# A change to a kernel

A Trainium2 kernel in Tile. Each change is traced through the code before it is run; then its result is given, and at the end why.

## The inputs

From the reference program:

~~~python
D_MODEL = 1024
BATCH = 1
SEQ = 512
DEPTH = 2
MOBA_HEAD_DIM = 128
MOBA_HEADS = D_MODEL // (2 * MOBA_HEAD_DIM)
MOBA_BLOCK = 256
MOBA_TOPK = 3
MOBA_QBLOCK = 32
GLA_DV = 128
GLA_HEADS = D_MODEL // (2 * GLA_DV)
GLA_DK = GLA_DV // 2
GLA_GATE_RANK = 16
GLA_GATE_NORM = 16.0
GLA_CHUNK = 64
GDN_DK = 128
GDN_DV = 128
GDN_HEADS = D_MODEL // GDN_DV
GDN_CONV = 4
GDN_CHUNK = 64
RPE_BUCKETS = 32
RPE_MAX_DIST = 2048
N_EXPERTS = 64
TOP_K = 6
N_GROUPS = 8
TOPK_GROUPS = 4
D_EXPERT = 256
D_SHARED = 256
ROUTED_SCALE = 2.5
MOE_BLOCK = 128
DEEPNORM_ALPHA = float((2 * DEPTH) ** 0.25)
DEEPNORM_BETA = float((8 * DEPTH) ** -0.25)
LN_EPS = 1e-5
NORM_EPS = 1e-6
N_EVEN = (DEPTH + 1) // 2
N_ODD = DEPTH // 2
MOBA_W = MOBA_HEADS * MOBA_HEAD_DIM
GLA_QK_W = GLA_HEADS * GLA_DK
GLA_V_W = GLA_HEADS * GLA_DV
EVEN_SPLITS = (MOBA_W, MOBA_W, MOBA_W, GLA_QK_W, GLA_QK_W, GLA_V_W, GLA_V_W, GLA_GATE_RANK)
EVEN_IN = sum(EVEN_SPLITS)
EVEN_MIX = MOBA_W + GLA_V_W
~~~

The reference program's inputs, by name, type and shape:

~~~text
x: float32 [1, 512, 1024]
c: float32 [1, 1024]
rpe_bias: float32 [32, 4]
ada_w: float32 [2, 1024, 6144]
ada_b: float32 [2, 6144]
ln_mix_g: float32 [2, 1024]
ln_mix_b: float32 [2, 1024]
ln_ffn_g: float32 [2, 1024]
ln_ffn_b: float32 [2, 1024]
ev_w_in: float32 [1, 1024, 3088]
ev_gk_w2: float32 [1, 16, 256]
ev_gk_b: float32 [1, 256]
ev_norm: float32 [1, 128]
ev_w_out: float32 [1, 1024, 1024]
od_w_in: float32 [1, 1024, 4112]
od_conv_w: float32 [1, 4, 3072]
od_a_log: float32 [1, 8]
od_dt_bias: float32 [1, 8]
od_norm: float32 [1, 128]
od_w_out: float32 [1, 1024, 1024]
moe_router_w: float32 [2, 1024, 64]
moe_router_b: float32 [2, 64]
moe_w_gate: float32 [2, 64, 1024, 256]
moe_w_up: float32 [2, 64, 1024, 256]
moe_w_down: float32 [2, 64, 256, 1024]
sh_w_gate: float32 [2, 1024, 256]
sh_w_up: float32 [2, 1024, 256]
sh_w_down: float32 [2, 256, 1024]
~~~

## The kernel

This version passes the check below. Parts that the changes do not touch are left out, as marked.

~~~python
import math
from contextlib import ExitStack
import numpy as np
import concourse.bass as bass
import concourse.tile as tile
from concourse import mybir
from concourse.bass import ds
F32 = mybir.dt.float32
FR = mybir.dt.float32r
BF = mybir.dt.bfloat16
I32 = mybir.dt.int32
AF = mybir.ActivationFunctionType
OP = mybir.AluOpType
PSUM = bass.MemoryType.PSUM
P = 128
D = 1024
KT = 8
S = 512
TT = 4
HD = 128
E = 64
# ... lines 22 to 33 stand in the diff
NORM_EPS = 1e-6
BIG = 1e30
TOP = 3e38
NT4 = 15
OOB = 4096.0
ALONE = SINGLE + FULL
def blocks():
    alone = [((k, 0, P),) for k in range(ALONE)]
    pairs, k = [], ALONE
    for n, w in WIDTHS:
        pairs += [((k + 2 * j, 0, w), (k + 2 * j + 1, w, P - w)) for j in range(n)]
        k += 2 * n
    out = alone[:SINGLE]
    for j, a in enumerate(alone[SINGLE:] + [None]):
        m = len(pairs) // (FULL + 1)
        out += pairs[j * m:(j + 1) * m] + [a] if a else pairs[j * m:]
    return out
BLOCKS = blocks()
SPE = (mybir.EngineType.SP,)
def const_array():
    i = np.arange(P)
    r, c = i[:, None], i[None, :]
    same = (r // 64) == (c // 64)
    cols = {
        "ident": r == c,
        "ones": np.ones((P, P)),
        "upper": r <= c,
        "lower": r > c,
        "supper": r < c,
        "u64": (r <= c) & same,
        "u64s": ((r <= c) & same) / 16.0,
        "l64s": ((r > c) & same) / 16.0,
        "mask_up": np.where(c >= r, 0.0, -BIG),
        "mask_lo": np.where(c < r, 0.0, BIG),
        "flip": r + c == P - 1,
        "iota": np.broadcast_to(c, (P, P)),
        "id16": (r % 16) == np.arange(16)[None, :],
        "mask32": ((r % 32) < 16) & (np.arange(32)[None, :] >= 16),
        "half0": (r % 32) < 16,
        "half1": (r % 32) >= 16,
        "part": np.broadcast_to(r, (P, 1)),
        "tile": np.broadcast_to(np.arange(TT) - 32.0, (P, TT)),
    }
    dist = np.arange(640) - 128
    d = np.maximum(dist, 0)
    large = 16 + np.floor(np.log(np.maximum(d, 16) / 16.0) / math.log(128.0) * 16 + 1e-9).astype(int)
    bucket = np.where(d < 16, d, np.minimum(large, 31))
    onehot = np.zeros((P, 640))
    onehot[bucket[dist >= 0], np.nonzero(dist >= 0)[0]] = 1.0
    onehot[32, dist < 0] = 1.0
    cols["onehot"] = onehot[:, ::-1]
    at, parts, n = {}, [], 0
    for k, v in cols.items():
        at[k] = (n, n + v.shape[1])
        n += v.shape[1]
        parts.append(np.asarray(v, np.float32))
    return np.ascontiguousarray(np.concatenate(parts, 1)), at
def side(*parts):
    live = [[s[0] if s else 0.0, 1.0 / n, k, g] for k, (g, n, *s) in enumerate(parts)]
    while live:
        p = min(live)
        if next(p[3], live) is live:
            live.remove(p)
        else:
            yield
        p[0] += p[1]
def merge(*parts):
    for _ in side(*parts):
        pass
class Kernel:
    def __init__(self, ctx, tc, d, tap=None, upto=99):
        self.ctx, self.tc, self.nc, self.d = ctx, tc, tc.nc, d
        self.tap = tap or (lambda *a: None)
        self.upto = upto
    def pool(self, name, bufs=1, ctx=None, **kw):
        return (ctx or self.ctx).enter_context(self.tc.tile_pool(name=name, bufs=bufs, reuse_waits="tile", **kw))
    def setup(self):
        nc, d = self.nc, self.d
        self.cp = self.pool("const")
        self.small = self.pool("small")
        self.ring = self.pool("ring")
        self.ws = self.pool("ws")
        self.x4 = self.pool("x4")
        self.ps = self.pool("ps", space=PSUM)
        self.fill_on = False
        _, at = const_array()
        n = at["onehot"][0]
        self.call = self.cp.tile([P, n], F32, name="call")
        c8 = self.cp.tile([P, KT], F32, name="c8")
        nc.scalar.dma_start(c8, d["c"].rearrange("b (p k) -> p (b k)", k=KT))
        nc.scalar.dma_start(self.call, d["consts"][:, :n])
        self.c = {k: self.call[:, a:b] for k, (a, b) in at.items() if b <= n}
        self.ident = self.c["ident"]
        self.cact = self.cp.tile([P, KT], F32, name="cact")
        nc.scalar.activation(self.cact, c8, AF.Silu)
        self.mhalf = self.cp.tile([P, 16], F32, name="mhalf")
        nc.vector.memset(self.mhalf, -0.5)
        self.lncol = self.cp.tile([P, 4, 2, KT], F32, name="lncol")
        self.abcol = self.cp.tile([P, 2, 6, KT], F32, name="abcol")
        self.mod = self.cp.tile([P, 2, 6, KT], F32, name="mod")
    def columns(self):
# ... lines 135 to 143 left out
        for k, n in enumerate(("ln_mix_g", "ln_mix_b", "ln_ffn_g", "ln_ffn_b")):
# ... lines 145 to 153 left out
        return self.ps.tile([P, n], dt, tag=tag, name="ps_" + tag, bufs=self.PB[tag])
# ... lines 155 to 158 left out
        return self.ring.tile([P, 2048], F32, tag="w", name="wslot", bufs=self.NRING)
# ... lines 160 to 164 left out
    def split(self, v, eng=None):
        nc = self.nc
        _, k, n = v.shape
        hi = self.ws.tile([P, k, n], FR, tag="whi", name="whi", bufs=2, padded_shape=[P, k, 2048 // k])
        lo = self.ws.tile([P, k, n], FR, tag="wlo", name="wlo", bufs=2, padded_shape=[P, k, 2048 // k])
# ... lines 170 to 172 left out
    def mm3(self, out, pairs):
        n = len(pairs)
        for i, ((ah, al), (bh, bl)) in enumerate(pairs):
# ... lines 176 to 183 left out
    def ada_slabs(self, l, g, pool, ends, slot=None, acc=None):
# ... lines 185 to 218 left out
    def rows_here(self, new, which, l):
        t = []
        for k in range(2):
            t.append(new("lnrow"))
            self.row(t[k], self.lncol[:, 2 * which + k, l, :])
        return t
    def rows_next(self, new, which, l, nxt):
# ... lines 226 to 233 left out
        for k in range(2):
            t.append(new("lnrow"))
# ... lines 236 to 279 left out
    def out_project(self, mixed, w_out, grow, xsrc, fill):
# ... lines 281 to 285 left out
        for t in range(TT):
# ... lines 287 to 289 left out
            self.x.append(x)
        for q in (0, 1, 2):
            ws = [self.split(self.slab(w_out, 256 * (q + k), 256)) for k in range(1 + q // 2)]
            fill()
            for t in range(TT):
                for k, w in enumerate(ws):
                    cs = slice(256 * (q + k), 256 * (q + k) + 256)
                    pt = self.ptile("mm")
# ... lines 298 to 301 left out
    def new_mixed(self):
        return [self.x4.tile([P, D], F32, tag="x", name="mixed", bufs=TT) for _ in range(TT)]
    def mixer0(self, hT, t4, fill):
# ... lines 305 to 316 left out
                pt = self.ptile("mm")
# ... lines 318 to 365 left out
                pt = self.ptile("mm")
# ... lines 367 to 372 left out
                pt = self.ptile("mm")
# ... lines 374 to 381 left out
        def gla():
            qe, ke, kn, eb = G["qe"], G["ke"], G["kn"], G["eb"]
            Sst = [new("Sst", [P, 8, P]) for _ in range(2)]
# ... lines 385 to 437 left out
                    pt = self.ptile("mm")
# ... lines 439 to 442 left out
        def biases():
# ... lines 444 to 447 left out
            tab = new("tab", [P, 1024])
            onehot = new("onehot", [P, 640])
            nc.scalar.dma_start(onehot, d["consts"][:, -640:])
            for a, b in ((0, 512), (512, 640)):
                pt = self.ptile("sm")
                nc.tensor.matmul(pt[:4, :b - a], rb, onehot[:33, a:b], start=True, stop=True)
                nc.vector.tensor_copy(tab[:4, a:b], pt[:4, :b - a])
            nc.scalar.dma_start(tabd, tab[:4, :640])
# ... lines 456 to 490 left out
        gv = [new("gv", [P, TT, 256]) for _ in range(2)]
# ... lines 492 to 495 left out
        next(gg)
# ... lines 497 to 507 left out
            pt = self.ptile("mm")
# ... lines 509 to 531 left out
        pt = self.ptile("mm")
# ... lines 533 to 556 left out
    def mixer1(self, hT, t4, st, gate, onorm, cr, hp):
# ... lines 558 to 566 left out
        pt = self.ptile("mm")
# ... lines 568 to 592 left out
        for k, n in enumerate(("upper", "lower", "ones")):
# ... lines 594 to 653 left out
                pt = self.ptile("mm")
# ... lines 655 to 658 left out
    def gdn_n(self, G, p):
# ... lines 660 to 666 left out
        for i, x in enumerate((kr, qr)):
# ... lines 668 to 683 left out
        for i, n in enumerate(("beta", "bg", "egl")):
# ... lines 685 to 690 left out
        for j in range(2):
# ... lines 692 to 704 left out
            dec.append((er, dt, dn))
# ... lines 706 to 718 left out
            pK, pQ = self.ptile("mm"), self.ptile("mm")
# ... lines 720 to 741 left out
            pt = self.ptile("mm")
# ... lines 743 to 757 left out
        M = 8
# ... lines 759 to 783 left out
        A, M, (T, V, Y) = p["A"], 8, p["inv"]
# ... lines 785 to 884 left out
    def route(self, l, hT, wp, M, w):
# ... lines 886 to 890 left out
        pt = self.ptile("mm")
# ... lines 892 to 938 left out
        place, placeb = self.places(M, wp)
# ... lines 940 to 946 left out
        ps = self.ptile("tr")
# ... lines 948 to 977 left out
    def share(self, M):
        nc = self.nc
        cnt, posm, k = M["count"], M["posm"], ALONE
        over = M["pool"].tile([P, TT, max(m for m, _ in WIDTHS)], F32, name="over")
# ... lines 982 to 992 left out
    def places(self, M, wp):
# ... lines 994 to 1002 left out
        nc.vector.tensor_scalar(key[:, :SINGLE], iota[:, :SINGLE], -1.0, 2048.0, op0=OP.mult, op1=OP.add)
# ... lines 1004 to 1019 left out
        nc.vector.tensor_copy(M["order"], pe[:1, :E])
# ... lines 1021 to 1026 left out
        ex, oh, nb = w[:L, :2 * E], w[:L, 2 * E:5 * E].rearrange("p (k e) -> p k e", e=E), w[:E, 5 * E:5 * E + 4]
# ... lines 1028 to 1052 left out
    def slots_of(self, M, pos, vals, places):
        nc, ohs = self.nc, []
        for j in places:
            oh = self.tab.tile([P, TT, P], BF, tag="oh", name="oh", bufs=2)
            for t in range(TT):
                nc.vector.tensor_scalar(oh[:, t], self.c["iota"], pos[:, t, j:j + 1], None, op0=OP.is_equal)
            ohs.append(oh)
# ... lines 1060 to 1062 left out
        for j, oh in zip(places, ohs):
            for t in range(TT):
                nc.tensor.matmul(o, oh[:, t], vals[:, t, j], start=(j == places[0] and t == 0),
                                 stop=(j == places[-1] and t == TT - 1))
        s = self.tab.tile([P, 5], F32, tag="sv", name="sv", bufs=2)
        nc.vector.tensor_copy(s, o)
        t1 = self.tab.tile([P, 3], F32, tag="t1", name="t1", bufs=8)
        idx = self.tab.tile([P, 1], I32, tag="idx", name="idx", bufs=8)
        a, wt, tok = t1[:, 0:1], t1[:, 1:2], t1[:, 2:3]
        nc.vector.scalar_tensor_tensor(a, s[:, 1:2], 128.0, s[:, 0:1], op0=OP.mult, op1=OP.add)
        nc.vector.tensor_scalar(idx, a, OOB, None, op0=OP.add)
        nc.vector.tensor_scalar(tok, a, OOB, None, op0=OP.add)
        nc.vector.tensor_scalar(wt, s[:, 2:3], s[:, 3:4], s[:, 4:5], op0=OP.add, op1=OP.add)
        yield idx, wt, tok
    def gather(self, M, idx, w, tok):
        xg = M["xg"][M["n"] % len(M["xg"])]
        M["n"] += 1
        self.nc.gpsimd.indirect_dma_start(out=xg, out_offset=None, in_=M["hd"],
                                          in_offset=bass.IndirectOffsetOnAxis(ap=idx, axis=0),
                                          bounds_check=S - 1, oob_is_err=False)
        return {"xg": xg, "wt": w, "tok": tok}
    def weight(self, M, l, e, j, slot=None):
        src, k = self.d[("moe_w_gate", "moe_w_up", "moe_w_down")[j]], (KT, KT, 2)[j]
        src = src[l, e] if isinstance(e, int) else src[l, ds(e, 1)].rearrange("o a b -> (o a) b")
        v = (self.eslot(M) if slot is None else slot).rearrange("p (k c) -> p k c", k=k)
        self.nc.sync.dma_start(v, src.rearrange("(p k) c -> p k c", k=k))
        return v
    def turn(self, M, G):
        nc = self.nc
        xT = G["xT"] = M["pool"].tile([P, KT, P], F32, tag="xT", name="xT", bufs=2)
        xv = G["xg"].rearrange("p (c k) -> p k c", k=KT)
        for g in range(2):
            pt = self.ptile("tr")
            for k in range(4):
                nc.tensor.transpose(pt[:, k * P:(k + 1) * P], xv[:, 4 * g + k, :], self.ident)
            nc.scalar.activation(xT[:, 4 * g:4 * g + 4], pt.rearrange("p (k c) -> p k c", k=4), AF.Copy)
    def widen(self, M, G):
        nc, xT = self.nc, G["xT"]
        pg = self.ptile("mm")
        h = G["h"] = M["pool"].tile([P, FE], F32, tag="hh", name="hh", bufs=2)
        for j in range(2):
            cs = slice(FE * j, FE * j + FE)
            for i in range(KT):
                for a, n, w in G["w"]:
                    nc.tensor.matmul(pg[a:a + n, cs], xT[:, i, a:a + n], w[j][:, i], start=(i == 0), stop=(i == KT - 1))
            if j == 0:
                nc.scalar.activation(h, pg[:, cs], AF.Silu)
                yield
            else:
                nc.vector.scalar_tensor_tensor(h, h, G["wt"], pg[:, cs], op0=OP.mult, op1=OP.mult)
    def turn_back(self, M, G):
        nc = self.nc
        pt = self.ptile("sm")
        hv = G["h"].rearrange("p (c k) -> p k c", k=2)
        for k in range(2):
            nc.tensor.transpose(pt[:, k * P:(k + 1) * P], hv[:, k, :], self.ident)
        G["hT"] = M["pool"].tile([P, 2, P], F32, tag="hT", name="hT", bufs=2)
        nc.vector.tensor_copy(G["hT"].rearrange("p k c -> p (k c)"), pt[:, :2 * P])
    def narrow(self, M, G):
        nc, hT, pool = self.nc, G["hT"], M["pool"]
        if "y" not in G:
            G["y"] = [pool.tile([P, D], FR, tag=n, name=n, bufs=2) for n in ("yh", "yl")]
            G["oh"] = pool.tile([P, TT, P], FR, tag="ohs", name="ohs", bufs=2)
        (yh, yl), oh = G["y"], G["oh"]
        for h in range(2):
            py = self.ptile("mm")
            cs = slice(512 * h, 512 * h + 512)
            for k in range(2):
                for a, n, w in G["w"]:
                    nc.tensor.matmul(py[a:a + n], hT[:, k, a:a + n], w[2][:, k, cs], start=(k == 0), stop=(k == 1))
            y = self.wk("y")
            nc.vector.tensor_mul(y, py, M["grow"][:, cs])
            nc.scalar.activation(yh[:, cs], y, AF.Copy)
            nc.vector.tensor_sub(yl[:, cs], y, yh[:, cs].bitcast(F32))
        for t in range(TT):
            nc.vector.tensor_scalar(oh[:, t], self.c["iota"], G["tok"], float(-P * t), op0=OP.subtract, op1=OP.is_equal)
    def combine(self, Gs, t, h):
        nc, cs = self.nc, slice(512 * h, 512 * h + 512)
        po = self.ptile("tr")
        for i, G in enumerate(Gs):
            for k, y in enumerate(G["y"]):
# ... lines 1144 to 1158 stand in the diff
        parts = [self.wk("sh") for _ in range(2)]
        def gate(t):
            pt = self.ptile("mm")
            self.project(pt[:, :FE], hT, t, wg)
            hh = wp.tile([P, FE], F32, tag="shh", name="shh", bufs=2)
            nc.scalar.activation(hh, pt[:, :FE], AF.Silu)
            return hh
        def up(t, hh):
            pt = self.ptile("mm")
            self.project(pt[:, :FE], hT, t, wu)
            nc.vector.tensor_mul(hh, hh, pt[:, :FE])
            pt = self.ptile("tr")
            hv = hh.rearrange("p (c k) -> p k c", k=2)
            for k in range(2):
                nc.tensor.transpose(pt[:, k * P:(k + 1) * P], hv[:, k, :], self.ident)
            nc.vector.tensor_copy(parts[t // 2][:, 256 * (t % 2):256 * (t % 2) + 256], pt[:, :256])
        for t in range(0, TT, 2):
            for u in [(t + k, gate(t + k)) for k in range(2)]:
                up(*u)
        return [p[:, 256 * k:256 * k + 256].rearrange("p (k c) -> p k c", k=2) for p in parts for k in range(2)]
    def shared_end(self, t, h, parts, wd):
        nc = self.nc
        cs = slice(512 * h, 512 * h + 512)
        py = self.ptile("mm")
        for k in range(2):
            nc.tensor.matmul(py, parts[t][:, k], wd[:, k, cs], start=(k == 0), stop=(k == 1))
        nc.vector.tensor_add(self.x[t][:, cs], py, self.x[t][:, cs])
    def moe_in(self, l, new, rows, here):
        nc, tc = self.nc, self.tc
        M = self.M = {"hd": tc.dram_tile([S, D], F32, name=f"hd{l}"), "n": 0}
        hT = self.new_hT()
        for t in range(TT):
            h = new("h")
            mv = self.ln_stats(self.x[t])
            self.ln_next(self.x[t], mv, rows, h)
            self.ln_shift(mv)
            self.ln_here(self.x[t], mv, here, nc.gpsimd, nc.gpsimd)
            self.tap(f"x1_{l}_{t}", self.x[t])
            nc.gpsimd.tensor_scalar(self.x[t], self.x[t], ALPHA, 0.0, op0=OP.mult, op1=OP.add)
            nc.scalar.dma_start(M["hd"][t * P:(t + 1) * P], h)
            self.put_hT(hT, t, h)
        return hT
    def moe(self, l, hT, nxt, pre=None):
        nc, pool, M = self.nc, self.tab, self.M
        M["posm"] = pool.tile([P, TT, E], F32, tag="posm", name="posm")
        tb = M["tb"] = pool.tile([P, 2 * D], BF, tag="tb", name="tb")
        n = TT * E
        M["vals"] = tb[:, :5 * n].rearrange("p (t e c) -> p t e c", t=TT, e=E)
        M["mb"] = tb[:, 6 * n:7 * n].rearrange("p (t e) -> p t e", t=TT)
        M["base"] = tb[:, 7 * n:7 * n + 2 * LANES].bitcast(F32)
        lists = pool.tile([P, 2 * E + LANES + 2], F32, tag="lists", name="lists")
        M["count"] = lists[:, E + LANES + 2:]
        M["order"], M["list"] = lists[0:1, :E].bitcast(I32), lists[0:1, E:E + LANES + 1].bitcast(I32)
        M["cnt"] = lists[:E, E + LANES + 1:E + LANES + 2]
        grow = M["grow"] = pool.tile([P, D], F32, tag="grow", name="grow")
        wd = M["wd"] = pool.tile([P, 2, D], F32, tag="wd", name="wd")
        M["xg"] = [pool.tile([P, D], F32, name=f"xg{k}") for k in range(NXG)]
        for t in M["xg"]:
            nc.gpsimd.memset(t, 0.0)
        W, G, at, nsl = [], [], [], [0]
        NB = len(BLOCKS)
        def slots():
            if nsl[0] < NB:
                g = self.slots_of(M, M["posm"], M["vals"], [x[0] for x in BLOCKS[nsl[0]]])
                nsl[0] += 1
                yield next(g)
                at.append(next(g))
            yield
        def ahead():
            if at:
                G.append(self.gather(M, *at.pop(0)))
        def fetch():
            if len(W) == NB:
                return
            b = BLOCKS[len(W)]
            es = [i if i < SINGLE else nc.values_load(
                M["order"][:, i:i + 1], engines=SPE, min_val=0, max_val=E - 1,
                skip_runtime_bounds_check_because="the places are a permutation of the experts") for i, _, _ in b]
            w = [[self.weight(M, l, e, j) for e in es] for j in range(3)]
            W.append([(a, n, [w[j][k] for j in range(3)]) for k, (_, a, n) in enumerate(b)])
        with ExitStack() as es:
            wp = M["pool"] = self.pool(f"moe{l}", ctx=es)
            self.row(grow, self.mod[:, l, 5])
            wr = self.split(self.slab(self.d["moe_router_w"][l], 0, E))
            ws = [self.slab(self.d[n][l], 0, FE) for n in ("sh_w_gate", "sh_w_up")]
            self.route(l, hT, wp, M, wr)
            for b in range(SINGLE):
# ... lines 1246 to 1253 stand in the diff
            parts = self.shared(l, hT, wp, ws)
            self.tap(f"posm{l}", M["posm"])
        self.hes.close()
        with ExitStack() as es:
            M["pool"] = self.pool(f"exp{l}", ctx=es)
            todo, units = [], []
            for _ in range(NXG - SINGLE):
                merge((slots(), 2))
                ahead()
            merge((slots(), 2))
            for b in range(NB + 1):
                up, sl = None, slots()
                next(sl)
                if b < NB:
                    fetch()
                    if b == 0:
                        self.turn(M, G[0])
                    G[b]["w"] = W[b]
                    up = self.widen(M, G[b])
                    next(up)
                if b > 0:
                    self.turn_back(M, G[b - 1])
                if b + 1 < NB:
                    ahead()
                    self.turn(M, G[b + 1])
                for u in units[:4]:
                    u()
                if up:
                    next(up, None)
                next(sl, None)
                for u in units[4:]:
                    u()
                units = []
                if b > 0:
                    self.narrow(M, G[b - 1])
                    todo.append(G[b - 1])
                if b == NB - 2 and pre:
                    pre(False)
                if b == NB - 8:
                    wds = [wd[:, 1], wd[:, 0]]
                    new = lambda n: wds.pop()
                    M["rows"] = self.rows_here(new, 1, l) if nxt is None else self.rows_next(new, 1, l, nxt)
                if len(todo) == 2 or todo and b >= NB - 1:
                    units += [lambda g=todo, t=t, h=h: self.combine(g, t, h) for t in range(TT) for h in range(2)]
                    todo = []
                if b == 4:
                    self.route_extra(M)
                if 4 <= b < 20 and b % 2 == 0:
                    self.shared_end((b - 4) // 4, b // 2 % 2, parts, wd)
            self.extra(M, l)
            M["h"], M["mv"] = M["xg"] + [M["tb"].bitcast(F32)], []
            def sums(t):
                for u in units[2 * t:2 * t + 2]:
                    u()
            def stats(t):
                M["mv"].append(self.ln_stats(self.x[t]))
            mv = M["mv"]
            def norm(t, eng, eng2):
                x = self.x[t]
                nc.scalar.activation(x, x, AF.Identity, bias=mv[t][:, 3:4], scale=mv[t][:, 2:3])
                eng.tensor_mul(x, x, M["rows"][0])
                yield
                eng2.tensor_add(x, x, M["rows"][1])
                nc.sync.dma_start(self.d["out"][0][t * P:(t + 1) * P], x)
                yield
            with self.tc.manual_schedule(engines={mybir.EngineType.DVE, mybir.EngineType.Pool}):
                first = norm(0, nc.gpsimd, nc.gpsimd)
                for t in range(TT):
                    sums(t)
                    if nxt and t:
                        self.ln_next(self.x[t - 1], mv[t - 1], M["rows"], M["h"][t - 1])
                    stats(t)
                    if nxt and t == 0:
                        pre(True)
                    if not nxt and t:
                        self.ln_shift(mv[t - 1])
                        if t < 3:
                            next(first)
                if nxt:
                    self.ln_next(self.x[3], mv[3], M["rows"], M["h"][3])
                else:
                    merge((norm(1, nc.vector, nc.vector), 1))
                    merge((norm(2, nc.vector, nc.gpsimd), 1))
                    self.ln_shift(mv[3])
                    merge((norm(3, nc.vector, nc.vector), 1))
    def moe_end(self, l, xd, early):
        nc, M = self.nc, self.M
        hT = self.new_hT()
        for t in range(TT):
            self.put_hT(hT, t, M["h"][t])
            early(hT, t)
        r = self.tab.tile([P, 2048], F32, tag="w2", name="here", bufs=NW2)
        r = [r[:, D:], r[:, :D]]
        here = self.rows_here(lambda n: r.pop(), 1, l)
        for t in range(TT):
            eng = (nc.vector, nc.gpsimd)[t // 2]
            self.ln_shift(M["mv"][t])
            self.ln_here(self.x[t], M["mv"][t], here, eng, eng)
            nc.scalar.dma_start(xd[t * P:(t + 1) * P], self.x[t])
        return hT
    def extra(self, M, l):
        nc, tc, pool = self.nc, self.tc, M["pool"]
        n = nc.values_load(M["list"][0:1, 0:1], min_val=0, max_val=LANES)
        ws = [self.slot()] + [self.tab.tile([P, 2048], F32, tag="w2", name="xw", bufs=NW2) for _ in range(2)]
        y, oh = (self.ws.tile([P, 2048], FR, tag=n, name=n, bufs=2) for n in ("whi", "wlo"))
        with tc.For_i(0, n, 1) as i:
            q = nc.values_load(M["list"][0:1, ds(i + 1, 1)], min_val=0, max_val=E - 1)
            e = nc.values_load(M["order"][0:1, ds(q, 1)], min_val=0, max_val=E - 1)
            b = pool.tile([P, 1], F32, name="xb")
            pos = pool.tile([P, TT, 1], F32, name="xpos")
            vals = pool.tile([P, TT, 1, 5], BF, name="xvals")
            nc.vector.tensor_copy(b, M["base"][:, ds(i, 1)])
            nc.vector.tensor_copy(vals, M["vals"][:, :, ds(q, 1), :])
            nc.vector.tensor_scalar(pos, M["posm"][:, :, ds(q, 1)], b, None, op0=OP.subtract)
            G = self.gather(M, *list(self.slots_of(M, pos, vals, [0]))[1])
            G["w"] = [(0, P, [self.weight(M, l, e, j, ws[j]) for j in range(3)])]
            G["y"], G["oh"] = [y[:, :D], y[:, D:]], oh[:, :TT * P].rearrange("p (t s) -> p t s", t=TT)
            self.turn(M, G)
            for _ in self.widen(M, G):
                pass
            self.turn_back(M, G)
            self.narrow(M, G)
            for t in range(TT):
                for h in range(2):
                    self.combine([G], t, h)
    def start(self, hT, t4):
        nc, d = self.nc, self.d
        xT = [t4.tile([P, 2, S], F32, tag="t4", name="xT") for _ in range(4)]
        for t in range(TT):
            x = t4.tile([P, D], F32, tag="t4", name="x0")
            nc.scalar.dma_start(x, d["x"][0, t * P:(t + 1) * P])
            xv = x.rearrange("p (c k) -> p k c", k=KT)
# ... lines 1386 to 1424 left out
    def run(self):
# ... lines 1426 to 1430 left out
        with ExitStack() as es:
            t4 = self.pool("t40", bufs=NT4, ctx=es)
# ... lines 1433 to 1436 left out
            def fill(n=3):
                for _ in range(n):
# ... lines 1439 to 1447 left out
            while len(todo) > 2:
# ... lines 1449 to 1453 left out
            while todo or queue:
# ... lines 1455 to 1458 left out
        self.tab = self.pool("tab0", ctx=tes)
        wg = []
        def pre(last):
            if last:
                wg[0] = self.split(wg[0], nc.gpsimd)
            else:
                wg.append(self.slab(d["od_w_in"][0], 3072, 256))
# ... lines 1466 to 1475 left out
        for k, n in enumerate(("od_a_log", "od_dt_bias")):
# ... lines 1477 to 1479 left out
            pt = self.ptile("mm")
# ... lines 1481 to 1486 left out
        with ExitStack() as es:
            t4 = self.pool("t41", ctx=es)
            mixed = self.mixer1(hT, t4, self.pool("gdn", ctx=es), gate, onorm, cr, hp)
# ... lines 1490 to 1501 left out
        self.tab = self.pool("tab1")
# ... lines 1503 to 1527 left out
~~~

## The check

Each version is built for the chip and then run in the instruction-level simulator with its race detector on. The run must end, and the outputs must be finite and agree with the reference within bounds. A version can fail by a data race, a semaphore race, a deadlock, NaN or inf, wrong values, a read of memory that it has not written, or a refusal by the build. The simulator fills memory that was never written with NaN and refuses most reads of bytes that still belong to an earlier tile. Tile gives a tile its slot at its first write; tiles of one tag take their slots in the order in which the code first writes them, while other ready work may be reordered; a deadlock over slots is found when the kernel is built.

## Change 1, to the kernel above

~~~diff
--- before.py
+++ after.py
@@ -22,12 +22,13 @@
 TOPK = 6
 FE = 256
 CAP = 128
-SINGLE = 2
+SINGLE = 3
 NXG = 3
-FULL = 6
+FULL = 5
 WIDTHS = ((12, 96), (16, 64))
 NW2 = 4
-NX = 2
+NW3 = 1
+NX = 1
 LANES = 64
 ALPHA = float(4 ** 0.25)
 LN_EPS = 1e-5
@@ -1144,15 +1145,18 @@
                 nc.tensor.matmul(po, G["oh"][:, t], y[:, cs], start=(i + k == 0), stop=(i == len(Gs) - 1 and k == 1))
         nc.vector.tensor_add(self.x[t][:, cs], self.x[t][:, cs], po)
     def eslot(self, M):
-        k = M["w"] = (M.get("w", -1) + 1) % (3 + NW2 + 4 + NX)
+        k = M["w"] = (M.get("w", -1) + 1) % (3 + NW2 + NW3 + 4 + NX)
         if k < 3:
             return self.slot()
         if k < 3 + NW2:
             return self.tab.tile([P, 2048], F32, tag="w2", name="wslot2", bufs=NW2)
+        k -= NW3
+        if k < 3 + NW2:
+            return self.tab.tile([P, 2048], F32, tag="w3", name="wslot3", bufs=NW3)
         if k < 7 + NW2:
             tag = ("whi", "wlo")[(k - NW2) % 2]
             return self.ws.tile([P, 2048], FR, tag=tag, name=tag, bufs=2).bitcast(F32)
-        return M["pool"].tile([P, 2048], F32, tag="wx", name="wslot3", bufs=NX)
+        return M["pool"].tile([P, 2048], F32, tag="wx", name="wslot4", bufs=NX)
     def shared(self, l, hT, wp, ws):
         nc = self.nc
         wg, wu = self.split(ws[0]), self.split(ws[1])
@@ -1246,8 +1250,8 @@
                 merge((slots(), 2))
                 ahead()
             self.share(M)
-            fetch()
-            fetch()
+            for _ in range(SINGLE):
+                fetch()
             nc.sync.dma_start(wd, self.d["sh_w_down"][l].rearrange("(p k) c -> p k c", k=2))
             for k in range(2):
                 nc.gpsimd.tensor_mul(wd[:, k], wd[:, k], grow)
~~~

### Trace

1. The diff, hunk by hunk.
   - Constants: SINGLE goes 2 to 3, FULL 6 to 5, NW3 = 1 is new, NX goes 2 to 1. This touches `blocks()`, the pinned keys in `places`, and the weight slots.
   - `eslot`: there is a new tag "w3" in `self.tab`, [P, 2048] F32, 8 KiB per partition, one buffer. Tag "wx" falls to one buffer. `k` is shifted before the later tests.
   - `moe`: the two `fetch()` calls before `shared` become three.
   - Implicit: `for _ in range(NXG - SINGLE)` runs zero times instead of once, and the `for b in range(SINGLE)` loop runs three times.

2. Block list. ALONE = 3 + 5 = 8, as before. There are 12 + 16 = 28 pairs. `m = len(pairs) // (FULL + 1)` = 28 // 6 = 4. Out come 3 singles, five groups of 4 pairs plus one alone (25 blocks), and the last 8 pairs. NB = 36. Before: 2 + 6·5 + 4 = 36. Every place 0..63 appears once, since the pairs still begin at k = 8.

3. Is expert 2 now addressed correctly? `fetch` uses `i if i < SINGLE`, so block 2 loads expert 2 statically. `places` writes `key[:, :SINGLE]` as 2048 − iota, so experts 0, 1 and 2 hold the highest keys in that order. The use of the keys is not printed, but this write follows SINGLE. `share` starts at `k = ALONE` = 8, so making slots for block 2 before `share` reads a place outside that start. Its remaining body is left out.

4. Slot and gather counts. Before: two `slots`/`ahead` rounds in the first pool, one in the second, then one extra `slots`: nsl = 4, three gathers. Now 3 + 0 + 1 = 4 slots and three gathers. At b = 0, `turn(M, G[0])` comes before `ahead()`, which gathers G[3] into xg[0]; `turn` is the reader of xg[0] and precedes that write in the code. At b = 35, `b + 1 < NB` is false. `at` never underruns at `G[b + 1]`. Equal to the earlier sequence.

5. `eslot` by hand. Modulus: 3 + 4 + 1 + 4 + 1 = 13, as before.
   - raw 0, 1, 2: ring tag "w".
   - raw 3..6: "w2", four buffers.
   - raw 7: k becomes 6, 6 < 7, "w3".
   - raw 8: k = 7, 7 < 11, `(7 - 4) % 2` = 1, "wlo".
   - raw 9, 10, 11: k = 8, 9, 10, giving "whi", "wlo", "whi".
   - raw 12: k = 11, "wx".
   `M["w"]` keeps the raw value, so the rotation is sound. Shapes are all [P, 2048] and the weight view splits them by k = 8 or 2.

6. Which slots do the early fetches take? Each single takes three tiles, gate, up, down. Before, two fetches took raw 0..5: ring and w2 only. Now the third takes raw 6 (w2), raw 7 (w3), raw 8 (wlo). So block 2's down weight sits in a "wlo" buffer, fetched before `parts = self.shared(l, hT, wp, ws)`. "wx" is first needed at raw 12, at b = 0 in the loop, where `M["pool"]` is the exp pool, so no wx tile is taken from the closing pool.

7. Who else takes "wlo", bufs=2, around there? In code order: A, the lo half of `wr = self.split(...)`; B, block 2's down weight; C, the lo half of `wg` in `shared`; Dd, the lo half of `wu`. A is freed once `route` has used it, so C can take that buffer. B is held until its last reader. Dd needs either B or C released.

8. Can B be released first? Its readers are the matmuls on `w[2]` in `narrow(M, G[2])`, traced at b = 3. They write a `self.ptile("mm")` tile. `shared`'s `gate` and `up` write "mm" tiles earlier in the code, and tiles of one tag are first written in code order. `up(0)` reads `wu`, so it cannot complete without Dd. PSUM is 8 banks, so the many "mm" tiles between `shared` and b = 3 need the tiles of `up` to be freed, and those are freed only after `up` is complete. B therefore waits on Dd, and Dd on B.

9. Is there a second tie? The ring tag: the slabs for wr, `sh_w_gate` and `sh_w_up` are followed by block 0's three weights. If NRING is 3, as the `k < 3` test suggests though its value is not printed, block 0's down weight waits for the `sh_w_up` slab, which is freed by the split into `wu`, again Dd. `narrow(M, G[0])` then also waits on Dd, and its "mm" tile precedes that of block 2.

10. Can C be released first instead? C's readers are `gate(0)`..`gate(3)`. The order is gate 0, gate 1, up 0, up 1, gate 2, gate 3, up 2, up 3. For C to go, the matmuls of gates 2 and 3 must run while up 0 and up 1 are unfinished. That takes "mm" buffers for up 0, up 1, gate 2 and gate 3 at once, with the first write of up 0 and up 1 made from the hi half alone. PB["mm"] and the body of `mm3` are left out. The "tr" and "sm" tags share the 8 banks. In addition the `hh` of gates 2 and 3 waits on tag "shh", bufs=2, held by up 0 and up 1. The escape needs at least four mm buffers and a matmul schedule that leaves two groups open. With fewer buffers, or with a first matmul that reads the lo half, it closes.

11. Before the change the same four tiles were A, C, Dd only: `fetch` touched raw 0..5, and "wlo" was first used at raw 7 or later inside the loop, after the tiles of `shared` in code order. So the cycle is new with the third early fetch.

12. Remaining places. Within the loop, W[b+3] is fetched at b. A pair takes 6 tiles; from b = 1 on, the tile 13 back from its last one is in W[b+1], whose readers are traced later. Earlier, W[b+2] at b reached W[b], also with later readers. The weight DMAs wait on slots that widen and narrow free without needing the newer weights, so this ring by itself makes progress.

13. Space. `self.tab` grows 8 KiB in both layers; the exp pool shrinks 8 KiB. During the moe pool phase, where hT is still open, the net is +8 KiB. The total cannot be formed from printed lines, so a refusal for space stays possible but unshown. No new operand kind appears: the "wlo" tile viewed as F32 was used before.

14. Weighing. Addressing, counts and rotation hold. The finding is the "wlo" tag: block 2's down weight occupies one of two buffers before `shared` asks for two more, and its readers stand behind `shared` in the "mm" order. The only way out depends on unprinted buffer counts and is narrow. The forecast is that the build finds a cycle over slots, with a lack of SBUF space as the next possibility.

Verdict before the run: it deadlocks (chance of passing: 17 in 100).

### Result

The version deadlocked.

~~~text
DeadlockException: Deadlock detected!
Tile wlo_3260 (needed by I-3262, InstTensorTensor from kernel.py::172) is waiting for a slot of tag 'wlo' (without tag= or offset=, a tile's tag is its name) of pool 'ws' (bufs=2); all of that tag's slots are held by wlo_3250, wlo_3256.
Tile wslot_3238 (needed by I-3239, InstDMACopy from kernel.py::1089) is waiting for a slot of tag 'w' of pool 'ring' (bufs=3); all of that tag's slots are held by wslot_2965, wslot_3234, wslot_3236.
Tile ps_mm_3406 (needed by I-3407, InstMatmult from kernel.py::177) is waiting for a slot of tag 'mm' of pool 'ps' (bufs=3); all of that tag's slots are held by ps_mm_3319, ps_mm_3349, ps_mm_3379.
Tile shh_3404 (needed by I-3405, InstActivation from kernel.py::1168) is waiting for a slot of tag 'shh' (without tag= or offset=, a tile's tag is its name) of pool 'moe0' (bufs=2); all of that tag's slots are held by shh_3290, shh_3317.
Tile whi_3541 (needed by I-3542, InstDMACopy from kernel.py::1089) is waiting for a slot of tag 'whi' (without tag= or offset=, a tile's tag is its name) of pool 'ws' (bufs=2); all of that tag's slots are held by whi_3255, whi_3259.
Tile oh_3726 (needed by I-3727, InstTensorScalarPtr from kernel.py::1059) is waiting for a slot of tag 'oh' (without tag= or offset=, a tile's tag is its name) of pool 'tab0' (bufs=2); all of that tag's slots are held by oh_3619, oh_3624.
If the tiles on a line above must be live at the same time, raise bufs= for their tag or give some of them another tag.
  line 1528, in kernel: with tile.TileContext(nc) as tc:
~~~

## Trying a fix

Steps 7 and 8 found it: `wlo_3250` is B, `wlo_3256` is C and `wlo_3260` is Dd. `mm (bufs=3)` closes step 10's escape. B's fetch must follow `shared` in code order, which needs no extra buffer.

~~~diff
--- before.py
+++ after.py
@@ -1251,5 +1251,5 @@
                 ahead()
             self.share(M)
-            for _ in range(SINGLE):
+            for _ in range(SINGLE - 1):
                 fetch()
             nc.sync.dma_start(wd, self.d["sh_w_down"][l].rearrange("(p k) c -> p k c", k=2))
@@ -1257,4 +1257,5 @@
                 nc.gpsimd.tensor_mul(wd[:, k], wd[:, k], grow)
             parts = self.shared(l, hT, wp, ws)
+            fetch()
             self.tap(f"posm{l}", M["posm"])
         self.hes.close()
~~~

Two early fetches take raw 0 to 5. Raw 8, in "wlo", now follows both splits of `shared` and waits only for a half that the gates or ups release. Block 2 is still fetched before the loop, so the distance of three blocks stays. The space of "w3" beside the open hT, and unprinted users of the weight slots inside the loop, remain risks; neither is shown to fail, so a pass is likelier. Chance of passing: 80 in 100.

The patched version passed the check.

The pass confirms that fetching block 2 behind `shared` removes the circle; this was not run on a chip. The patch cures the fault but orders more than it needs. "must follow `shared`" is too strong: gate and up, raw 6 and 7, could have kept their place ahead of `shared` in the code, and the down weight has to follow only the two splits at the head of `shared`. A second "w3" buffer would take raw 8 out of "wlo", at 8 KiB more, for which room beside the open hT is not shown; this is untested.

## Why change 1 failed

Two rules decide it: tiles of one tag are first written in code order, as the check states, and a slot comes free only after its tile's last use, here a read. Before the change, the early fetches ended at raw 5, so no weight took a "whi" or "wlo" buffer ahead of the splits in `shared`.

On a chip. The build stops while the instructions are being ordered, so no program exists and nothing reaches a chip.

The trace in hindsight. Steps 6 to 8 decided it. Step 10 is borne out: its escape needed "at least four mm buffers", and the message shows bufs=3. `PB["mm"]` was not printed, so that step had left the outcome open.

Step 9 guessed NRING as 3; the message confirms it, and wslot_2965 is likely the `sh_w_up` slab.

Step 11 is false in "the same four tiles were A, C, Dd only": those are three tiles.

Step 13's doubt about space is settled by the patched version, which keeps `NW3 = 1` and `NX = 1` and was built. It also fetches W[b+3] at b, so its pass agrees with step 12. Step 3's use of the keys rested on left-out lines; the pass agrees with it.

To carry over. When a prefetch that rotates over borrowed tags is made longer or moved earlier, list the tag of every tile it now takes before the next user of those tags, and count the buffers of each tag. Where they do not suffice for the prefetched tile and the tiles that the next user holds at once, check that the prefetched tile's last reader does not wait on that user, directly or through the order of another tag.
